# A change to a kernel

A Trainium2 kernel in raw Bass. Each change is traced through the code before it is run; then its result is given, and at the end why.

## The inputs

From the reference program:

~~~python
D_MODEL = 2048
BATCH = 1
SEQ = 256
DEPTH = 2
N_MIXERS = 2
N_ATTN_LAYERS = (DEPTH + 1) // 2
N_REC_LAYERS = DEPTH // 2
N_HEADS = 16
HEAD_DIM = D_MODEL // N_HEADS
MOBA_BLOCK = 256
MOBA_TOPK = 3
Q_CHUNK = 32
NUM_BUCKETS = 32
MAX_DISTANCE = 4096
D_RNN = D_MODEL
N_GATE_BLOCKS = 16
GATE_BLOCK = D_RNN // N_GATE_BLOCKS
CONV_WIDTH = 4
LRU_C = 8.0
D_FF = 4 * D_MODEL
EPS = 1e-6
kernel_name = "moba_rglru_interleaved_trunk"
_drawn_inputs = setup_inputs
def setup_inputs(seed: int = 0) -> dict:
    key = jax.random.key(seed)
    ks = jax.random.split(key, 20)
    f32 = jnp.float32
    nrm = lambda k, shape, s: jax.random.normal(k, shape, f32) * s
    u = jax.random.uniform(ks[13], (N_REC_LAYERS, D_RNN), f32, 0.9, 0.999)
    a0 = u ** (1.0 / LRU_C)
    lam = jnp.log(a0) - jnp.log1p(-a0)
    return {
        "x": nrm(ks[0], (BATCH, SEQ, D_MODEL), 1.0),
        "rel_bias": nrm(ks[1], (NUM_BUCKETS, N_HEADS), 0.5),
        "mix_norm": 1.0 + nrm(ks[2], (DEPTH, D_MODEL), 0.02),
        "mlp_norm": 1.0 + nrm(ks[3], (DEPTH, D_MODEL), 0.02),
        "final_norm": 1.0 + nrm(ks[4], (D_MODEL,), 0.02),
        "attn_w_qkv": nrm(ks[5], (N_ATTN_LAYERS, D_MODEL, 3 * N_HEADS * HEAD_DIM), D_MODEL ** -0.5),
        "attn_w_o": nrm(ks[6], (N_ATTN_LAYERS, N_HEADS * HEAD_DIM, D_MODEL), D_MODEL ** -0.5),
        "rec_w_in": nrm(ks[7], (N_REC_LAYERS, D_MODEL, 2 * D_RNN), D_MODEL ** -0.5),
        "rec_conv_w": nrm(ks[8], (N_REC_LAYERS, CONV_WIDTH, D_RNN), CONV_WIDTH ** -0.5),
        "rec_conv_b": nrm(ks[9], (N_REC_LAYERS, D_RNN), 0.01),
        "rec_w_rg": nrm(ks[10], (N_REC_LAYERS, N_GATE_BLOCKS, GATE_BLOCK, GATE_BLOCK), GATE_BLOCK ** -0.5),
        "rec_b_rg": nrm(ks[11], (N_REC_LAYERS, D_RNN), 0.01),
        "rec_w_ig": nrm(ks[12], (N_REC_LAYERS, N_GATE_BLOCKS, GATE_BLOCK, GATE_BLOCK), GATE_BLOCK ** -0.5),
        "rec_b_ig": nrm(ks[14], (N_REC_LAYERS, D_RNN), 0.01),
        "rec_lambda": lam,
        "rec_w_out": nrm(ks[15], (N_REC_LAYERS, D_RNN, D_MODEL), D_RNN ** -0.5),
        "mlp_w1": nrm(ks[16], (DEPTH, D_MODEL, D_FF), D_MODEL ** -0.5),
        "mlp_w2": nrm(ks[17], (DEPTH, D_FF, D_MODEL), D_FF ** -0.5),
    }
def setup_inputs(seed=0):
    import zlib
    import numpy as np
    out = dict(_drawn_inputs(seed))
    spreads = {}
    factors = {'mix_norm': 3.576,
     'final_norm': 23.732,
     'rec_conv_b': 19.404,
     'rec_b_rg': 169.377,
     'rec_b_ig': 31.142,
     'mlp_norm': 5.136}
    for name, (base, spread) in spreads.items():
        noise = np.random.default_rng([zlib.crc32(name.encode()), seed]).standard_normal(out[name].shape)
        drawn = base * np.exp(spread * noise) if base else spread * noise
        out[name] = __import__('jax').numpy.asarray(drawn.astype(out[name].dtype))
    for name, factor in factors.items():
        out[name] = (out[name] * factor).astype(out[name].dtype)
    return out
~~~

## The kernel

This version passes the check below. Parts that the changes do not touch are left out, as marked.

~~~python
import math
from contextlib import ExitStack
import numpy as np
import concourse.bass as bass
from concourse import mybir
P = 128
SEQ, D, HEADS, HD, DFF = 256, 2048, 16, 128, 8192
TT = SEQ // P
NB = 512
KT = D // P
UNITS = D // NB
PIECE_KT = 2
# ... lines 13 to 17 left out
AHEAD = 3
QUARTERS = DFF // D
# ... lines 20 to 22 left out
SCALE = HD ** -0.5
# ... lines 24 to 27 left out
(V_MIX0, V_MIX1, V_MLP0, V_MLP1, V_CB, V_BR, V_BI, V_LAM, V_W0) = range(9)
# ... lines 29 to 39 left out
def count_uses():
    read, fulls = [0] * 8, [0] * 8
    uses = {}
    def part(keys, iterations=1):
        here, here_full = [0] * 8, [0] * 8
        for key, bank, accumulator in keys:
            uses[key] = [bank, read[bank] + here[bank], 0, fulls[bank] + here_full[bank], 0]
            here[bank] += 1
            here_full[bank] += not accumulator
        for key, bank, _ in keys:
            if iterations > 1:
                uses[key][2], uses[key][4] = here[bank], here_full[bank]
        for b in range(8):
            read[b] += here[b] * iterations
            fulls[b] += here_full[b] * iterations
# ... lines 55 to 58 left out
    def x_blocks(name):
        return [((name, r), 4 + r % 4, False) for r in range(KT // 2)]
# ... lines 61 to 63 left out
    def residual(name, extra):
# ... lines 65 to 67 left out
        return keys + [((name, "xT", r), 6 + r % 2, False) for r in range(KT // 2)]
    def mlp(name):
# ... lines 70 to 72 left out
        for u in range(UNITS):
            keys += acc((name, "w2", u), 2 * (u % 2))
        return keys
    def qkv(name, attn):
        return acc((name, "q"), 0) + acc((name, "k"), 2) + attn + acc((name, "v"), 4) + \
            pair((name, "qT"), 6) + pair((name, "kT"), 6)
# ... lines 79 to 85 stand in the diff
    part(mlp("mlp0"), QUARTERS)
    part(x_blocks("x1") + acc(("xr0",), 0))
    part(rec("") + acc(("xr",), 0), UNITS - 1)
    part(rec("3") + residual("out", []))
    part(mlp("mlp1"), QUARTERS)
    return uses
USES = count_uses()
PARTS = [("qkv0", 3, 1), ("qkv", 3, HEADS // GH - 1), ("o", UNITS, 1), ("mlp0", 2 * UNITS, QUARTERS),
         ("xr0", 1, 1), ("rec", 2, UNITS - 1), ("gate3", 1, 1), ("out", UNITS, 1),
         ("mlp1", 2 * UNITS, QUARTERS)]
# ... lines 96 to 100 left out
SPLIT0 = {"x0": (0, 0), "attn": (8, 2), "attn3": (14, 0), "o": (16, 0), "mlp0": (24, 8), "x1": (56, 0),
          "": (64, 1), "3": (67, 0), "out": (68, 0), "mlp1": (76, 8)}
SQUARED0 = {"mlp0": (0, 4), "mlp1": (16, 4)}
# ... lines 104 to 116 left out
REC_STEPS = {
# ... lines 118 to 127 left out
def trunk(nc, x, rel_bias, mix_norm, mlp_norm, final_norm, attn_w_qkv, attn_w_o, rec_w_in, rec_conv_w,
# ... lines 129 to 135 left out
    def sem(name):
        return ctx.enter_context(nc.semaphore(name))
    xs = sb("xs", [P, TT, D])
    xT_hi, xT_lo = (sb(f"xT_{w}", [P, KT, SEQ], f32r) for w in ("hi", "lo"))
    hT_hi, hT_lo = (sb(f"hT_{w}", [P, KT, SEQ], f32r) for w in ("hi", "lo"))
    raw = sb("raw", [P, RAW_SLOTS, CHUNK_KT, NB])
    w_hi, w_lo = (sb(f"w_{w}", [P, HL_SLOTS, PIECE_KT, NB], f32r) for w in ("hi", "lo"))
    nat = sb("nat", [P, 2, TT, NB])
    junk = sb("junk", [P, NB], bf16)
    ident = sb("ident", [P, P])
    vecs = sb("vecs", [P, NVEC, KT])
    gvec = sb("gvec", [P, NVEC - GV0, GH])
    poly = sb("poly", [P, 5, KT])
# ... lines 149 to 156 left out
    rows96 = sb("rows96", [96, 2, P])
# ... lines 158 to 162 left out
    qT, kT, V = tile_of(0, GH, SEQ), tile_of(1024, GH, SEQ), tile_of(2048, TT, NB)
# ... lines 164 to 169 left out
    gate_w = tile_of(8208, 2 * GH, P)
    gain = tile_of(0, D)
    bank = [ctx.enter_context(nc.psum_tensor(f"bank{b}", [P, NB], f32)) for b in range(8)]
    bank_full = [sem(f"bank_full{b}") for b in range(8)]
    bank_read = [sem(f"bank_read{b}") for b in range(8)]
    dist_dram = nc.dram_tensor("dist_dram", (HEADS, P, 384), f32, kind="Internal").ap()
# ... lines 176 to 182 stand in the diff
    dist_stored = sem("dist_stored")
    bias_loaded = sem("bias_loaded")
    raw_full = [sem(f"raw_full{s}") for s in range(RAW_SLOTS)]
    hi_split = sem("hi_split")
    lo_split = sem("lo_split")
    used = sem("used")
# ... lines 189 to 197 left out
    vecs_ready = sem("vecs_ready")
# ... lines 199 to 218 left out
    def of(key):
        return bank[USES[key][0]]
# ... lines 221 to 223 left out
    def taken(eng, key, i=0):
        b, n, step, _, _ = USES[key]
        eng.wait_ge(bank_read[b], number((n + 1, step), i))
# ... lines 227 to 230 left out
    def piece_no(part, j, i, more=0):
        return number((PIECE0[part] + j + more, PER_LOOP[part]), i)
    def fills(ins, key):
        ins.then_inc(bank_full[USES[key][0]], 1)
    def reads(ins, key):
        ins.then_inc(bank_read[USES[key][0]], 1)
    class Order:
# ... lines 238 to 246 left out
        def link(self, ins):
            self.n += 1
            ins.then_inc(self.done, 1)
            self.eng.wait_ge(self.done, number((self.base + self.n, self.step), self.i))
    block = ctx.enter_context(nc.Block())
    @block.sync
    def _(sp):
        def chunk(part, j, i, src):
            c = PIECE0[part] // 2 + j
            if c >= RAW_SLOTS:
                sp.wait_ge(lo_split, piece_no(part, 2 * j, i, 2 - 2 * RAW_SLOTS))
            sp.dma_start(raw[:, c % RAW_SLOTS, :, :], src).then_inc(raw_full[c % RAW_SLOTS], 16)
        def unit(part, u, i, w, col, q=None, between=None):
            w = w.rearrange("(q c k p) n -> q c p k n", c=CPU_, k=CHUNK_KT, p=P)
            for c in range(CPU_):
                chunk(part, u * CPU_ + c, i, w[0 if q is None else q, c, :, :, bass.ds(col, NB)])
                if between:
                    between(c)
        def load_x(b):
            sp.dma_start(xs[:, :, b * NB:(b + 1) * NB], x_rows[:, :, b * NB:(b + 1) * NB])\
              .then_inc(x_loaded[b], 16)
        def projection_loads(part, w):
            for t in range(0, UNITS * PPU, 2):
# ... lines 270 to 279 stand in the diff
        projection_loads("o", attn_w_o[0])
        def mlp_loads(part, layer):
            with sp.Fori(0, QUARTERS) as i:
                for u in range(UNITS):
                    unit(part, u, i, mlp_w1[layer], i * D + u * NB)
                for u in range(UNITS):
                    unit(part, UNITS + u, i, mlp_w2[layer], u * NB, q=i)
        mlp_loads("mlp0", 0)
        unit("xr0", 0, 0, rec_w_in[0], 0)
        with sp.Fori(0, UNITS - 1) as i:
            unit("rec", 0, i, rec_w_in[0], i * NB + D)
            unit("rec", 1, i, rec_w_in[0], i * NB + NB)
        unit("gate3", 0, 0, rec_w_in[0], D + (UNITS - 1) * NB)
        projection_loads("out", rec_w_out[0])
        mlp_loads("mlp1", 1)
        for b in (3, 0, 2, 1):
            sp.wait_ge(y_out[b], 1)
            sp.dma_start(out_rows[:, :, b * NB:(b + 1) * NB], xs[:, :, b * NB:(b + 1) * NB])\
              .then_inc(stored, 16)
        sp.wait_ge(stored, 16 * UNITS)
    @block.gpsimd
    def _(pool):
        order = Order(pool, pool_order)
        order.link(pool.memset(ident[:, :], 0.0))
        pool.affine_select(out=ident[:, :], in_=ident[:, :], compare_op=ALU.not_equal, fill=1.0, base=0,
                           pattern=[[-1, P]], channel_multiplier=1).then_inc(ident_ready, 1)
        pool.wait_ge(rb_loaded, 16)
        pool.memset(by_dist[:, SEQ:384], MASKED)
        for b, first, end in bucket_runs():
            last = pool.tensor_copy(by_dist[:, SEQ - end:SEQ - first],
                                    rbT[:, b:b + 1].to_broadcast([HEADS, end - first]))
# ... lines 311 to 327 left out
        pool.dma_start(gain, bass.AP(final_norm.tensor, 0, [[0, P], [1, D]])).then_inc(gain_loaded, 16)
    @block.scalar
    def _(act):
        order = Order(act, act_order)
        def split_hi(part, j, i):
            p = PIECE0[part] + j
            if part == "mlp1" and isinstance(i, int) and j >= PER_LOOP[part]:
                return
            c = p // 2
            if p % 2 == 0:
                act.wait_ge(raw_full[c % RAW_SLOTS],
                            number((16 * (c // RAW_SLOTS + 1), 2 * PER_LOOP[part]), i))
            if p >= HL_SLOTS:
                act.wait_ge(used, piece_no(part, j, i, 1 - HL_SLOTS))
            k = p % 2 * PIECE_KT
            act.activation(w_hi[:, p % HL_SLOTS, :, :], raw[:, c % RAW_SLOTS, k:k + PIECE_KT, :], ACT.Copy)\
               .then_inc(hi_split, 1)
        def evacuate(part, u, key, norm, i, to):
            act.wait_ge(used, piece_no(part, (u + 1) * PPU, i))
            act.wait_ge(rstd_ready, norm + 1)
            for t in range(TT):
                reads(act.activation(to[:, t, :], of((*key, t))[:, :], ACT.Copy,
                                     scale=rstd[:, norm, t:t + 1]), (*key, t))
        def hi_gained(key, r, vec, i=0):
            full(act, key, i)
            for kk in range(2):
                k = 2 * r + kk
                last = act.activation(xT_hi[:, k, :], of(key)[:, kk * SEQ:(kk + 1) * SEQ], ACT.Copy,
                                      scale=vecs[:, vec, k:k + 1])
            last.then_inc(hi_taken, 1)
        def sum_squares(norm, b):
            for t in range(TT):
                n = (norm * UNITS + b) * TT + t
                if n:
                    act.wait_ge(sums_ready, n)
                act.activation(junk[:, :], xs[:, t, b * NB:(b + 1) * NB], ACT.Square,
                               accum_out=sums[:, norm, t, b:b + 1]).then_inc(sums_ready, 1)
        def root_mean(norm):
# ... lines 366 to 393 stand in the diff
            for step in steps:
                what, h = step[0], int(step[1])
                if what == "E":
                    act.wait_ge(logits_ready, number((HEAD0[name][0] + h + 1, HEAD0[name][1]), i))
                    for t, (a, b) in enumerate(((0, P), (P, 384))):
# ... lines 399 to 401 left out
                if what == "C":
                    full(act, (name, "PT", h), i)
                    reads(act.activation(probsT[:, h, :], of((name, "PT", h))[:, 0:384], ACT.Copy),
                          (name, "PT", h))
                if what == "A":
# ... lines 407 to 409 left out
                    act.activation(hT_hi[:, bass.ds(g * GH + 2 * h, 2), :],
                                   of(key)[:, :].rearrange("p (a b) -> p a b", a=2), ACT.Copy)\
                       .then_inc(hi_taken, 1)
        def qkv_part(part, i):
            for t in range(3 * PPU):
                split_hi(part, t + AHEAD, i)
                if part == "qkv0":
                    start_steps(t)
                else:
                    attention_steps(LOOP_STEPS["act"].get(t, []), "attn", i)
# ... lines 420 to 425 left out
        qkv_part("qkv0", 0)
        with act.Fori(0, HEADS // GH - 1) as i:
            qkv_part("qkv", i)
        def after_block(name, u, norm, vec):
            for r in (2 * u, 2 * u + 1):
                hi_gained((name, "xT", r), r, vec)
            sum_squares(norm, u)
        def projection(name, norm, vec, steps):
            for t in range(UNITS * PPU):
                split_hi(name, t + AHEAD, 0)
                steps(t)
                if t - 3 in DONE:
                    after_block(name, DONE.index(t - 3), norm, vec)
            after_block(name, UNITS - 1, norm, vec)
            root_mean(norm)
        projection("o", 1, V_MLP0, lambda t: attention_steps(TAIL_STEPS["act"].get(t, []), "attn3", 0))
        def mlp_quarter(part, i, norm_after, final):
            for t in range(2 * UNITS * PPU):
                split_hi(part, t + AHEAD, i)
                u, k = divmod(t, PPU)
                if k == PPU - 1 and u < UNITS:
                    taken(act, (part, "w1", u, 1), i)
                    act.activation(nat[:, u % 2, :, :], nat[:, u % 2, :, :], ACT.Square).then_inc(squared, 1)
                if k == 2 and 1 <= u <= UNITS:
                    for r in range(2):
                        key = (part, "hT", u - 1, r)
                        full(act, key, i)
                        act.activation(hT_hi[:, 4 * (u - 1) + 2 * r:4 * (u - 1) + 2 * r + 2, :],
                                       of(key)[:, :].rearrange("p (a b) -> p a b", a=2), ACT.Copy)\
                           .then_inc(hi_taken, 1)
                if final and k == 1 and u > UNITS:
                    taken(act, (part, "w2", u - 1 - UNITS, 1), i)
                    sum_squares(norm_after, u - 1 - UNITS)
        def mlp(part, norm_after):
            with act.Fori(0, QUARTERS - 1) as i:
# ... lines 461 to 474 stand in the diff
                evacuate("xr0", 0, ("xr0",), 2, 0, nat[:, 0, :, :])
        def gv(vec, c):
            return gvec[:, vec - GV0, c:c + 1]
        def rec_steps(steps, tail, i):
            for step in steps:
                if step == "pad":
                    for r in range(2):
                        full(act, ("xrT" + tail, r), i)
                        reads(act.activation(xpad[:, 2 * r:2 * r + 2, PAD:],
                                             of(("xrT" + tail, r))[:, :].rearrange("p (a b) -> p a b", a=2),
                                             ACT.Copy), ("xrT" + tail, r))
                if step == "tanh_r":
                    for c in range(GH):
                        full(act, ("ri" + tail, c), i)
                        last = act.activation(t_r[:, c, :], of(("ri" + tail, c))[:, 0:SEQ], ACT.Tanh,
                                              scale=0.5, bias=gv(V_BR, c))
                    order.link(last)
                if step == "tanh_i":
                    for c in range(GH):
                        reads(act.activation(t_i[:, c, :], of(("ri" + tail, c))[:, SEQ:2 * SEQ], ACT.Tanh,
                                             scale=0.5, bias=gv(V_BI, c)), ("ri" + tail, c))
# ... lines 496 to 511 left out
                if step == "g_copy":
                    for r in range(2):
                        full(act, ("gT" + tail, r), i)
                        act.activation(g_t[:, 2 * r:2 * r + 2, :],
                                       of(("gT" + tail, r))[:, :].rearrange("p (a b) -> p a b", a=2), ACT.Copy)
                if step == "g_square":
                    for r in range(2):
                        reads(act.activation(g_2[:, 2 * r:2 * r + 2, :],
                                             of(("gT" + tail, r))[:, :].rearrange("p (a b) -> p a b", a=2),
# ... lines 521 to 524 left out
                if step == "y_hi":
                    act.wait_ge(y_ready, number((GROUP0[tail][0] + 1, GROUP0[tail][1]), i))
                    g = UNITS - 1 if tail else i
                    act.activation(hT_hi[:, bass.ds(g * GH, GH), :], g_t[:, :, :], ACT.Copy)\
                       .then_inc(hi_taken, 1)
        with act.Fori(0, UNITS - 1) as i:
# ... lines 531 to 539 stand in the diff
            rec_steps(REC_STEPS["act"].get(t, []), "3", 0)
        projection("out", 3, V_MLP1, lambda t: rec_steps(REC_STEPS["act"].get(t + PPU, []), "3", 0))
        mlp("mlp1", 4)
        act.activation(poly[:, 0, 0:1], eps[:, :], ACT.Sqrt)
        taken(act, ("mlp1", "w2", UNITS - 1, 1), QUARTERS - 1)
        sum_squares(4, UNITS - 1)
        root_mean(4)
        act.wait_ge(rstd_ready, 5)
        act.wait_ge(gained, UNITS - 1)
        for b in (0, 1):
            for t in range(TT):
                last = act.activation(xs[:, t, b * NB:(b + 1) * NB], xs[:, t, b * NB:(b + 1) * NB], ACT.Copy,
# ... lines 552 to 554 left out
    def _(dve):
        order = Order(dve, dve_order)
        def split_lo(part, j, i):
            p = PIECE0[part] + j
            if part == "mlp1" and isinstance(i, int) and j >= PER_LOOP[part]:
                return
            k = p % 2 * PIECE_KT
            dve.wait_ge(hi_split, piece_no(part, j, i, 1))
            dve.tensor_tensor(w_lo[:, p % HL_SLOTS, :, :], raw[:, p // 2 % RAW_SLOTS, k:k + PIECE_KT, :],
                              w_hi[:, p % HL_SLOTS, :, :].bitcast(f32), ALU.subtract).then_inc(lo_split, 1)
        def lo_gained(key, r, vec, split, i=0):
            dve.wait_ge(hi_taken, split + 1)
            for kk in range(2):
                k = 2 * r + kk
                last = dve.scalar_tensor_tensor(xT_lo[:, k, :], of(key)[:, kk * SEQ:(kk + 1) * SEQ],
                                                vecs[:, vec, k:k + 1], xT_hi[:, k, :].bitcast(f32),
                                                ALU.mult, ALU.subtract)
            reads(last, key)
        def lo_plain(key, k, split, i):
            dve.wait_ge(hi_taken, split)
            reads(dve.tensor_tensor(hT_lo[:, k, :], of(key)[:, :].rearrange("p (a b) -> p a b", a=2),
# ... lines 576 to 578 left out
            dve.reduce_sum(ssum[:, norm, :], sums[:, norm, :, :], AX.X).then_inc(ssum_ready, 1)
            dve.wait_ge(rms_ready, norm + 1)
            dve.reciprocal(rstd[:, norm, :], rms[:, norm, :]).then_inc(rstd_ready, 1)
        def add_to_x(part, pieces, key, b, i):
            dve.wait_ge(used, piece_no(part, pieces, i))
            for t in range(TT):
# ... lines 585 to 614 stand in the diff
                order.link(dve.tensor_scalar(z, e, 2.0, None, ALU.add))
                order.link(dve.reciprocal(p, z))
                order.link(dve.tensor_tensor(z, e, p, ALU.mult))
                order.link(dve.tensor_tensor(z2, z, z, ALU.mult))
                order.link(dve.tensor_scalar(p, z2, 1.0 / 17, None, ALU.mult))
                for n in range(7, 0, -1):
                    order.link(dve.scalar_tensor_tensor(p, p, 1.0 / (2 * n + 1), z2, ALU.add, ALU.mult))
                order.link(dve.scalar_tensor_tensor(p, p, 1.0, z, ALU.add, ALU.mult))
                order.link(dve.tensor_scalar(low, lam, 0.0, 2.0, ALU.min, ALU.mult))
                order.link(dve.scalar_tensor_tensor(vecs[:, V_L2, :], p, -4.0, low, ALU.mult, ALU.add))
                order.link(dve.tensor_scalar(vecs[:, V_L4, :], vecs[:, V_L2, :], 2.0, None, ALU.mult))
        def attention_steps(steps, name, i):
            split = SPLIT0[name]
            g = i if name == "attn" else HEADS // GH - 1
            for step in steps:
                what, h = step[0], int(step[1])
                parts = ((0, P), (P, 384))
                if what == "L":
                    key = (name, "S", h)
                    full(dve, key, i)
                    dve.scalar_tensor_tensor(probs[:, h, 0:P], of(key)[:, 0:P], SCALE,
                                             bias[:, g * GH + h, P:SEQ], ALU.mult, ALU.add)
                    ins = dve.scalar_tensor_tensor(probs[:, h, P:384], of(key)[:, P:384], SCALE,
                                                   bias[:, g * GH + h, :], ALU.mult, ALU.add)
                    reads(ins, key)
                    taken(dve, key, i)
# ... lines 641 to 644 left out
                if what == "N":
                    dve.wait_ge(exp_done, number((HEAD0[name][0] + h + 1, HEAD0[name][1]), i))
                    order.link(dve.reciprocal(stat[:, 2, h, :], stat[:, 1, h, :]))
                    for t, (a, b) in enumerate(parts):
                        last = dve.tensor_scalar(probs[:, h, a:b], probs[:, h, a:b], stat[:, 2, h, t:t + 1],
                                                 None, ALU.mult)
# ... lines 651 to 654 left out
        def copy_heads(key, to, i):
            for r in range(2):
                full(dve, (*key, r), i)
                reads(dve.tensor_copy(to[:, 2 * r:2 * r + 2, :],
                                      of((*key, r))[:, :].rearrange("p (a b) -> p a b", a=2)), (*key, r))
        def qkv_part(part, i):
            for t in range(3 * PPU):
                split_lo(part, t + AHEAD, i)
                if part == "qkv0":
                    start_steps(t)
                else:
                    attention_steps(LOOP_STEPS["dve"].get(t, []), "attn", i)
# ... lines 667 to 670 left out
        qkv_part("qkv0", 0)
        dve.wait_ge(bias_loaded, 16)
        with dve.Fori(0, HEADS // GH - 1) as i:
            order.enter(GH, i)
            qkv_part("qkv", i)
            order.leave(HEADS // GH - 1)
        def projection(name, norm, vec, steps):
            for t in range(UNITS * PPU):
                split_lo(name, t + AHEAD, 0)
                steps(t)
                if t - 3 in DONE:
                    u = DONE.index(t - 3)
                    for r in (2 * u, 2 * u + 1):
                        lo_gained((name, "xT", r), r, vec, SPLIT0[name][0] + r)
# ... lines 685 to 687 left out
            for r in (KT // 2 - 2, KT // 2 - 1):
                lo_gained((name, "xT", r), r, vec, SPLIT0[name][0] + r)
            inverse_rms(norm)
        projection("o", 1, V_MLP0, lambda t: attention_steps(TAIL_STEPS["dve"].get(t, []), "attn3", 0))
        def mlp_quarter(part, norm, i, final=False):
            for t in range(2 * UNITS * PPU):
                split_lo(part, t + AHEAD, i)
                u, k = divmod(t, PPU)
                if k == 2 and 1 <= u <= UNITS:
                    for r in range(2):
                        n = 2 * (u - 1) + r
                        lo_plain((part, "hT", u - 1, r), slice(2 * n, 2 * n + 2),
                                 number((SPLIT0[part][0] + n + 1, SPLIT0[part][1]), i), i)
                if k == PPU - 1 and u < UNITS:
                    dve.wait_ge(used, piece_no(part, (u + 1) * PPU, i))
                    dve.wait_ge(rstd_ready, norm + 1)
                    for b in range(TT):
                        key = (part, "w1", u, b)
                        reads(dve.tensor_scalar(nat[:, u % 2, b, :], of(key)[:, :], rstd[:, norm, b:b + 1],
                                                0.0, ALU.mult, ALU.max), key)
                if k == PPU - 1 and u >= UNITS:
                    add_to_x(part, t + 1, (part, "w2", u - UNITS), u - UNITS, i)
                if final and k == 3 and u > UNITS:
# ... lines 711 to 713 left out
                    for n in range(TT):
                        last = dve.tensor_tensor(xs[:, n, b * NB:(b + 1) * NB], xs[:, n, b * NB:(b + 1) * NB],
                                                 gain[:, b * NB:(b + 1) * NB], ALU.mult)
                    last.then_inc(gained, 1)
        def mlp(part, norm):
            with dve.Fori(0, QUARTERS - 1) as i:
# ... lines 720 to 735 stand in the diff
            return gvec[:, vec - GV0, c:c + 1]
        def rec_steps(steps, tail, i):
            g = UNITS - 1 if tail else i
            n = GROUP0[tail]
            for step in steps:
                if step == "conv0":
                    order.link(dve.tensor_copy(gvec[:, :, :], vecs[:, GV0:NVEC, bass.ds(g * GH, GH)]))
                    taken(dve, ("xrT" + tail, 1), i)
                    for c in range(GH):
                        last = dve.tensor_scalar(xc[:, c, :], xpad[:, c, PAD:], gv(V_W0 + PAD, c), gv(V_CB, c),
                                                 ALU.mult, ALU.add)
                    order.link(last)
                if step in ("conv1", "conv2", "conv3"):
                    j = PAD - int(step[4])
                    for c in range(GH):
                        last = dve.scalar_tensor_tensor(xc[:, c, :], xpad[:, c, j:j + SEQ], gv(V_W0 + j, c),
                                                        xc[:, c, :], ALU.mult, ALU.add)
                    if j:
                        order.link(last)
                    else:
                        last.then_inc(conv_done, 1)
                if step == "u":
                    taken(dve, ("ri" + tail, GH - 1), i)
                    order.link(dve.scalar_tensor_tensor(t_i[:, :, :], t_i[:, :, :], 1.0, xc[:, :, :],
                                                        ALU.add, ALU.mult))
                if step == "a":
                    dve.wait_ge(root_done, number((n[0] + 1, n[1]), i))
                    order.link(dve.scalar_tensor_tensor(t_r[:, :, :], e_a[:, :, :], 1.0, t_r[:, :, :],
                                                        ALU.add, ALU.mult))
                    order.link(dve.tensor_scalar(t_r[:, :, :], t_r[:, :, :], 1.0, None, ALU.add))
                if step == "b":
                    order.link(dve.scalar_tensor_tensor(e_a[:, :, :], e_a[:, :, :], 1.0, root[:, :, :],
                                                        ALU.add, ALU.mult))
                    order.link(dve.tensor_tensor(e_a[:, :, :], e_a[:, :, :], t_i[:, :, :], ALU.mult))
                if step == "scan":
                    for c in range(GH):
                        last = dve.tensor_tensor_scan(root[:, c, :], t_r[:, c, :], e_a[:, c, :], 0.0,
                                                      ALU.mult, ALU.add)
                    order.link(last)
                if step == "g_poly":
                    taken(dve, ("gT" + tail, 1), i)
                    dve.scalar_tensor_tensor(g_2[:, :, :], g_2[:, :, :], 1.0, g_t[:, :, :], ALU.add, ALU.mult)\
                       .then_inc(g_poly_done, 1)
                if step == "gelu":
                    dve.wait_ge(g_tanh_done, number((n[0] + 1, n[1]), i))
                    order.link(dve.scalar_tensor_tensor(g_t[:, :, :], g_2[:, :, :], 1.0, g_t[:, :, :],
                                                        ALU.add, ALU.mult))
                if step == "y":
                    dve.scalar_tensor_tensor(g_t[:, :, :], root[:, :, :], 0.25, g_t[:, :, :],
                                             ALU.mult, ALU.mult).then_inc(y_ready, 1)
                if step == "y_lo":
                    dve.wait_ge(hi_taken, number((SPLIT0[tail][0] + 1, SPLIT0[tail][1]), i))
# ... lines 788 to 790 left out
        with dve.Fori(0, UNITS - 1) as i:
# ... lines 792 to 795 left out
            order.leave(UNITS - 1)
        for t in range(PPU):
            split_lo("gate3", t + AHEAD, 0)
            rec_steps(REC_STEPS["dve"].get(t, []), "3", 0)
        projection("out", 3, V_MLP1, lambda t: rec_steps(REC_STEPS["dve"].get(t + PPU, []), "3", 0))
# ... lines 801 to 804 left out
        for t in range(TT):
            last = dve.scalar_tensor_tensor(xs[:, t, b * NB:], xs[:, t, b * NB:], rstd[:, 4, t:t + 1],
                                            gain[:, b * NB:], ALU.mult, ALU.mult)
        last.then_inc(y_out[b], 1)
        dve.wait_ge(gained, UNITS - 1)
        for t in range(TT):
            last = dve.tensor_scalar(xs[:, t, 2 * NB:3 * NB], xs[:, t, 2 * NB:3 * NB], rstd[:, 4, t:t + 1],
                                     None, ALU.mult)
        last.then_inc(y_out[2], 1)
    @block.tensor
    def _(pe):
        def piece(part, j, i, key, lhs, before=None, k0=None):
# ... lines 817 to 824 left out
            for kk in range(PIECE_KT):
                k = k0 * PIECE_KT + kk
                wh, wl = w_hi[:, p % HL_SLOTS, kk, :], w_lo[:, p % HL_SLOTS, kk, :]
                for t in range(TT):
                    o, rows = of((*key, t))[:, :], slice(t * P, (t + 1) * P)
                    pe.matmul(o, hi[:, k, rows], wh, start=k == 0, stop=False)
                    pe.matmul(o, hi[:, k, rows], wl, start=False, stop=False)
                    last = pe.matmul(o, lo[:, k, rows], wh, start=False, stop=k == KT - 1)
            last.then_inc(used, 1)
        def x_block(key, r):
            free(pe, key)
            for kk in range(2):
                for t in range(TT):
                    k = 2 * r + kk
                    last = pe.transpose(of(key)[:, kk * SEQ + t * P:kk * SEQ + (t + 1) * P],
                                        xs[:, t, k * P:(k + 1) * P], ident[:, :])
            fills(last, key)
        def nat_block(key, slot, i):
            for r in range(2):
                free(pe, (*key, r), i)
                for kk in range(2):
                    for t in range(TT):
                        k = 2 * r + kk
                        last = pe.transpose(of((*key, r))[:, kk * SEQ + t * P:kk * SEQ + (t + 1) * P],
                                            nat[:, slot, t, k * P:(k + 1) * P], ident[:, :])
# ... lines 850 to 863 stand in the diff
                key = (name, {"S": "S", "T": "PT", "V": "PV"}[what], h)
                o = of(key)
                free(pe, key, i)
                if what == "S":
                    pe.matmul(o[:, 0:P], qT[:, h, 0:P], kT[:, h, 0:P], start=True, stop=True)
                    fills(pe.matmul(o[:, P:384], qT[:, h, P:SEQ], kT[:, h, :], start=True, stop=True), key)
                if what == "T":
                    pe.wait_ge(probs_ready, number((HEAD0[name][0] + h + 1, HEAD0[name][1]), i))
                    for n in range(3):
                        last = pe.transpose(o[:, n * P:(n + 1) * P], probs[:, h, n * P:(n + 1) * P], ident[:, :])
                    fills(last, key)
                if what == "V":
                    for n in range(2):
                        head = 2 * h + n
                        taken(pe, (name, "PT", head), i)
# ... lines 879 to 881 left out
                        last = pe.matmul(o[:, n * SEQ + P:(n + 1) * SEQ], V[:, 1, cols],
                                         probsT[:, head, SEQ:384], start=False, stop=True)
                    fills(last, key)
        def qkv_part(part, i, before=None):
            for t in range(3 * PPU):
                u = t // PPU
# ... lines 888 to 895 stand in the diff
                if t == 2 * PPU + 2:
                    taken(pe, (part, "k", 1), i)
                    nat_block((part, "kT"), 1, i)
        qkv_part("qkv0", 0, lambda k: taken(pe, ("x0", k)))
        with pe.Fori(0, HEADS // GH - 1) as i:
            qkv_part("qkv", i)
        def projection(name, steps, before):
            for t in range(UNITS * PPU):
# ... lines 904 to 906 left out
                if t - 2 in DONE:
                    u = DONE.index(t - 2)
                    taken(pe, (name, "acc", u, 1))
                    for r in (2 * u, 2 * u + 1):
                        x_block((name, "xT", r), r)
            taken(pe, (name, "acc", UNITS - 1, 1))
            for r in (KT // 2 - 2, KT // 2 - 1):
                x_block((name, "xT", r), r)
        def o_left(k):
            if k >= PPU - 2:
                taken(pe, ("attn3", "PV", k - (PPU - 2)))
            elif k == 0:
                taken(pe, ("attn", "PV", 1), HEADS // GH - 2)
                taken(pe, ("attn", "PV", 0), HEADS // GH - 2)
        attention_steps(TAIL_STEPS["pe"][-1], "attn3", 0)
        projection("o", lambda t: attention_steps(TAIL_STEPS["pe"].get(t, []), "attn3", 0), o_left)
        def mlp(part, source):
            with pe.Fori(0, QUARTERS) as i:
                for t in range(2 * UNITS * PPU):
                    u, k = divmod(t, PPU)
                    if u < UNITS:
                        piece(part, t, i, (part, "w1", u), xT,
                              (lambda k: taken(pe, (source, "xT", k))) if u == 0 else None)
                    else:
                        piece(part, t, i, (part, "w2", u - UNITS), hT,
                              (lambda k: taken(pe, (part, "hT", k // 2, k % 2), i)) if u == UNITS else None)
                    if k == 1 and 1 <= u <= UNITS:
# ... lines 934 to 949 stand in the diff
                if step == "xrT":
                    staged()
                    nat_block(("xrT" + tail,), 0, i)
                if step == "ri":
                    pe.wait_ge(gate_w_loaded, number((32 * (n[0] + 1), 32 * n[1]), i))
                    pe.wait_ge(conv_done, number((n[0] + 1, n[1]), i))
                    for c in range(GH):
                        key = ("ri" + tail, c)
                        free(pe, key, i)
                        for m in range(2):
                            last = pe.matmul(of(key)[:, m * SEQ:(m + 1) * SEQ], gate_w[:, m * GH + c, :],
                                             xc[:, c, :], start=True, stop=True)
                        fills(last, key)
                if step == "gT":
                    taken(pe, ("gate" + tail, 1), i)
                    nat_block(("gT" + tail,), 1, i)
        with pe.Fori(0, UNITS - 1) as i:
            for t in range(2 * PPU):
                piece("rec", t, i, ("gate",) if t < PPU else ("xr",), xT)
                rec_steps(REC_STEPS["pe"].get(t, []), "", i,
                          lambda: pe.wait_ge(bank_read[1], number((USES[("xr0", 1)][1] + 1, 1), i)))
        for t in range(PPU):
            piece("gate3", t, 0, ("gate3",), xT)
            rec_steps(REC_STEPS["pe"].get(t, []), "3", 0, lambda: taken(pe, ("xr", 1), UNITS - 2))
# ... lines 974 to 976 left out
        projection("out", lambda t: rec_steps(REC_STEPS["pe"].get(t + PPU, []), "3", 0, None), y_left)
        mlp("mlp1", "out")
    ctx.close()
_OUT = ((1, SEQ, D), "float32")
def kernel(**inputs):
    import concourse.bacc as _bacc
    from concourse.bass_utils import run_bass_kernel_spmd as _run
    names = ["x", "rel_bias", "mix_norm", "mlp_norm", "final_norm", "attn_w_qkv", "attn_w_o", "rec_w_in",
# ... lines 985 to 996 left out
~~~

## The check

Each version is built for the chip and then run in the instruction-level simulator with its race detector on. The run must end, and the outputs must be finite and agree with the reference within bounds. A version can fail by a data race, a semaphore race, a deadlock, NaN or inf, wrong values, a read of memory that it has not written, or a refusal by the build. The simulator fills memory that was never written with NaN and refuses most reads of bytes that still belong to an earlier tile.

## Change 1, to the kernel above

~~~diff
--- before.py
+++ after.py
@@ -79,7 +79,7 @@
     def rec(tail):
         return acc(("gate" + tail,), 2) + pair(("xrT" + tail,), 4) + \
             [(("ri" + tail, c), b, False) for c, b in enumerate((6, 7, 4, 5))] + pair(("gT" + tail,), 6)
-    part([(("vecs", 0), 0, False), (("vecs", 1), 1, False)] + x_blocks("x0"))
+    part([(("vecs", 0), 0, False), (("vecs", 1), 2, False)] + x_blocks("x0"))
     part(qkv("qkv0", []))
     part(qkv("qkv", attention("attn")), HEADS // GH - 1)
     part(residual("o", attention("attn3")))
@@ -176,7 +176,7 @@
     x_rows = x[0].rearrange("(t p) d -> p t d", p=P)
     out_rows = out[0].rearrange("(t p) d -> p t d", p=P)
     x_loaded = [sem(f"x_loaded{b}") for b in range(UNITS)]
-    vecs_loaded = sem("vecs_loaded")
+    vecs_loaded = [sem("vecs_loaded0"), sem("vecs_loaded1")]
     ident_ready = sem("ident_ready")
     rb_loaded = sem("rb_loaded")
     dist_ready = sem("dist_ready")
@@ -270,10 +270,10 @@
                 u, k = PROJECTION[t]
                 chunk(part, t // 2, 0, w.rearrange("(c k p) n -> c p k n", k=CHUNK_KT, p=P)
                       [k // 2, :, :, u * NB:(u + 1) * NB])
+        sp.dma_start(rows96[0:32, 0, :], mix_norm.rearrange("l (c p) -> (l c) p", p=P)).then_inc(vecs_loaded[0], 16)
         load_x(0)
-        load_x(1)
         for n in range(3):
-            unit("qkv0", n, 0, attn_w_qkv[0], n * D, between=(lambda c: c < 2 and load_x(2 + c)) if n == 0 else None)
+            unit("qkv0", n, 0, attn_w_qkv[0], n * D, between=(lambda c: c < 3 and load_x(1 + c)) if n == 0 else None)
         with sp.Fori(0, HEADS // GH - 1) as i:
             for n in range(3):
                 unit("qkv", n, i, attn_w_qkv[0], i * NB + (n * D + NB))
@@ -366,28 +366,33 @@
             act.wait_ge(ssum_ready, norm + 1)
             act.activation(rms[:, norm, :], ssum[:, norm, :], ACT.Sqrt, scale=1.0 / D, bias=eps[:, :])\
                .then_inc(rms_ready, 1)
-        act.dma_start(rows96[0:32, 0, :], mix_norm.rearrange("l (c p) -> (l c) p", p=P)).then_inc(vecs_loaded, 16)
-        act.dma_start(rows96[32:64, 0, :], mlp_norm.rearrange("l (c p) -> (l c) p", p=P)).then_inc(vecs_loaded, 16)
+        act.dma_start(rows96[32:64, 0, :], mlp_norm.rearrange("l (c p) -> (l c) p", p=P))\
+           .then_inc(vecs_loaded[0], 16)
         for n, v in ((4, rec_conv_b), (5, rec_b_rg), (6, rec_b_ig), (7, rec_lambda)):
             act.dma_start(rows96[n % 6 * KT:(n % 6 + 1) * KT, n // 6, :], v[0].rearrange("(c p) -> c p", p=P))\
-               .then_inc(vecs_loaded, 16)
+               .then_inc(vecs_loaded[n // 6], 16)
         act.dma_start(rows96[32:96, 1, :], rec_conv_w[0].rearrange("j (c p) -> (j c) p", p=P))\
-           .then_inc(vecs_loaded, 16)
+           .then_inc(vecs_loaded[1], 16)
         act.dma_start(rbT[:, :], rel_bias.rearrange("b h -> h b")).then_inc(rb_loaded, 16)
+        act.wait_ge(ident_ready, 1)
+        act.activation(junk[:, 0:1], ident[:, 0:1], ACT.Copy)
         act.wait_ge(vecs_ready, 1)
-        for r in range(4):
-            hi_gained(("x0", r), r, V_MIX0)
-            if r < AHEAD:
-                split_hi("qkv0", r, 0)
+        def left_hi(name, vec, t):
+            for r in (2 * t + 2, 2 * t + 3):
+                if r < KT // 2:
+                    hi_gained((name, r), r, vec)
+        left_hi("x0", V_MIX0, -1)
+        for j in range(AHEAD):
+            split_hi("qkv0", j, 0)
         def start_steps(t):
-            if t < 2:
-                for r in (4 + 2 * t, 5 + 2 * t):
-                    hi_gained(("x0", r), r, V_MIX0)
-            if 2 <= t < 2 + UNITS:
-                act.wait_ge(x_loaded[t - 2], 16)
-                sum_squares(0, t - 2)
+            left_hi("x0", V_MIX0, t)
+            if t in (3, 4):
+                for b in (2 * t - 6, 2 * t - 5):
+                    act.wait_ge(x_loaded[b], 16)
+                    sum_squares(0, b)
+            if t == 5:
+                root_mean(0)
             if t == 6:
-                root_mean(0)
                 act.wait_ge(min_ready, 1)
                 act.activation(poly[:, 1, :], poly[:, 0, :], ACT.Exp).then_inc(expl_ready, 1)
         def attention_steps(steps, name, i):
@@ -461,14 +466,11 @@
                 mlp_quarter(part, i, norm_after, False)
             mlp_quarter(part, QUARTERS - 1, norm_after, True)
         mlp("mlp0", 2)
-        for r in range(4):
-            hi_gained(("x1", r), r, V_MIX1)
+        left_hi("x1", V_MIX1, -1)
         for t in range(PPU):
             split_hi("xr0", t + AHEAD, 0)
-            if t < 2:
-                for r in (4 + 2 * t, 5 + 2 * t):
-                    hi_gained(("x1", r), r, V_MIX1)
-            if t == 2:
+            left_hi("x1", V_MIX1, t)
+            if t == 3:
                 sum_squares(2, UNITS - 1)
                 root_mean(2)
             if t == PPU - 1:
@@ -531,9 +533,9 @@
             order.enter(REC_LINKS_ACT, i)
             for t in range(2 * PPU):
                 split_hi("rec", t + AHEAD, i)
-                rec_steps(REC_STEPS["act"].get(t, []), "", i)
                 if t == 2 * PPU - 1:
                     evacuate("rec", 1, ("xr",), 2, i, nat[:, 0, :, :])
+                rec_steps(REC_STEPS["act"].get(t, []), "", i)
             order.leave(UNITS - 1)
         for t in range(PPU):
             split_hi("gate3", t + AHEAD, 0)
@@ -585,30 +587,31 @@
                 reads(dve.tensor_tensor(xs[:, t, b * NB:(b + 1) * NB], of((*key, t))[:, :],
                                         xs[:, t, b * NB:(b + 1) * NB], ALU.add), (*key, t))
         dve.memset(eps[:, :], EPS)
-        for n in range(2):
+        def take_vecs(n):
             full(dve, ("vecs", n))
-            ins = dve.tensor_copy(vecs[:, 6 * n:6 * n + 6, :],
-                                  of(("vecs", n))[:, 0:96].rearrange("p (a b) -> p a b", a=6))
-            reads(ins, ("vecs", n))
-        taken(dve, ("vecs", 1))
-        dve.tensor_scalar(vecs[:, V_BR:V_BI + 1, :], vecs[:, V_BR:V_BI + 1, :], 0.5, None, ALU.mult)\
-           .then_inc(vecs_ready, 1)
-        def lo_x0(r):
-            lo_gained(("x0", r), r, V_MIX0, SPLIT0["x0"][0] + r)
-        for r in range(4):
-            lo_x0(r)
-            if r < AHEAD:
-                split_lo("qkv0", r, 0)
+            reads(dve.tensor_copy(vecs[:, 6 * n:6 * n + 6, :],
+                                  of(("vecs", n))[:, 0:96].rearrange("p (a b) -> p a b", a=6)), ("vecs", n))
+        def left_lo(name, vec, t):
+            for r in (2 * t + 2, 2 * t + 3):
+                if r < KT // 2:
+                    lo_gained((name, r), r, vec, SPLIT0[name][0] + r)
+        take_vecs(0)
+        taken(dve, ("vecs", 0))
+        dve.tensor_scalar(vecs[:, V_BR, :], vecs[:, V_BR, :], 0.5, None, ALU.mult).then_inc(vecs_ready, 1)
+        left_lo("x0", V_MIX0, -1)
+        for j in range(AHEAD):
+            split_lo("qkv0", j, 0)
         lam, low, e, z, z2, p = vecs[:, V_LAM, :], poly[:, 0, :], poly[:, 1, :], poly[:, 2, :], \
             poly[:, 3, :], poly[:, 4, :]
         def start_steps(t):
-            if t < 2:
-                lo_x0(4 + 2 * t)
-                lo_x0(5 + 2 * t)
-            if t == 4:
+            left_lo("x0", V_MIX0, t)
+            if t == 3:
+                take_vecs(1)
+                taken(dve, ("vecs", 1))
+                order.link(dve.tensor_scalar(vecs[:, V_BI, :], vecs[:, V_BI, :], 0.5, None, ALU.mult))
                 order.link(dve.tensor_scalar(z, lam, -1.0, None, ALU.mult))
                 dve.tensor_tensor(low, lam, z, ALU.min).then_inc(min_ready, 1)
-            if t == 6:
+            if t == 5:
                 inverse_rms(0)
             if t == PPU:
                 dve.wait_ge(expl_ready, 1)
@@ -720,16 +723,11 @@
                 mlp_quarter(part, norm, i)
             mlp_quarter(part, norm, QUARTERS - 1, part == "mlp1")
         mlp("mlp0", 1)
-        def lo_x1(r):
-            lo_gained(("x1", r), r, V_MIX1, SPLIT0["x1"][0] + r)
-        for r in range(4):
-            lo_x1(r)
+        left_lo("x1", V_MIX1, -1)
         for t in range(PPU):
             split_lo("xr0", t + AHEAD, 0)
-            if t < 2:
-                lo_x1(4 + 2 * t)
-                lo_x1(5 + 2 * t)
-            if t == 2:
+            left_lo("x1", V_MIX1, t)
+            if t == 3:
                 dve.memset(xpad[:, :, 0:PAD], 0.0)
                 inverse_rms(2)
         def gv(vec, c):
@@ -850,14 +848,19 @@
                 fills(last, (*key, r))
         xT, hT = (xT_hi, xT_lo), (hT_hi, hT_lo)
         pe.wait_ge(ident_ready, 1)
-        pe.wait_ge(vecs_loaded, 16 * 7)
-        for n in range(2):
+        def turn_vecs(n, loads):
+            pe.wait_ge(vecs_loaded[n], 16 * loads)
             fills(pe.transpose(of(("vecs", n))[:, 0:96], rows96[:, n, :], ident[0:96, 0:96]), ("vecs", n))
-        def x0_blocks(first, end):
-            for r in range(first, end):
-                pe.wait_ge(x_loaded[r * 2 * P // NB], 16)
-                x_block(("x0", r), r)
-        x0_blocks(0, 4)
+        def left_blocks(name, t):
+            for r in (2 * t + 2, 2 * t + 3):
+                if r < KT // 2:
+                    if name == "x0":
+                        pe.wait_ge(x_loaded[r // 2], 16)
+                    else:
+                        taken(pe, ("mlp0", "w2", r // 2, 1), QUARTERS - 1)
+                    x_block((name, r), r)
+        turn_vecs(0, 4)
+        left_blocks("x0", -1)
         def attention_steps(steps, name, i):
             for step in steps:
                 what, h = step[0], int(step[1])
@@ -888,8 +891,10 @@
                 piece(part, t, i, (part, "qkv"[u]), xT, before if u == 0 else None)
                 if part == "qkv":
                     attention_steps(LOOP_STEPS["pe"].get(t, []), "attn", i)
-                elif t < 2:
-                    x0_blocks(4 + 2 * t, 6 + 2 * t)
+                else:
+                    left_blocks("x0", t)
+                    if t == 2:
+                        turn_vecs(1, 3)
                 if t == 2 * PPU - 3:
                     taken(pe, (part, "q", 1), i)
                     nat_block((part, "qT"), 0, i)
@@ -934,16 +939,10 @@
                         pe.wait_ge(squared, number((SQUARED0[part][0] + u, SQUARED0[part][1]), i))
                         nat_block((part, "hT", u - 1), (u - 1) % 2, i)
         mlp("mlp0", "o")
-        def x1_block(r):
-            taken(pe, ("mlp0", "w2", r // 2, 1), QUARTERS - 1)
-            x_block(("x1", r), r)
-        for r in range(4):
-            x1_block(r)
+        left_blocks("x1", -1)
         for t in range(PPU):
             piece("xr0", t, 0, ("xr0",), xT, lambda k: taken(pe, ("x1", k)))
-            if t < 2:
-                x1_block(4 + 2 * t)
-                x1_block(5 + 2 * t)
+            left_blocks("x1", t)
         def rec_steps(steps, tail, i, staged):
             n = GROUP0[tail]
             for step in steps:
~~~

### Trace

1. The hunks, in order.
   - `rec`/`part`: key `("vecs", 1)` moves from bank 1 to bank 2.
   - `vecs_loaded` becomes two semaphores.
   - SP: the `mix_norm` load moves here, and `load_x(1)` moves behind the first weight chunk.
   - ACT start: loads split over two semaphores; a copy `ident` to `junk`; `left_hi` takes two x0 blocks per step; `sum_squares(0, b)` at t = 3, 4; `root_mean(0)` at t = 5.
   - ACT x1: the same pacing, with sums at t = 3.
   - ACT `rec`: `evacuate` goes before `rec_steps` at t = 15.
   - DVE start: `take_vecs(0)` early, `take_vecs(1)` at t = 3, `V_BR` and `V_BI` halved separately, `inverse_rms(0)` at t = 5.
   - DVE x1: `left_lo`, with the memset and `inverse_rms(2)` at t = 3.
   - PE: `turn_vecs`, `left_blocks`, vecs 1 transposed at t = 2, x1 blocks paced.

2. Are the load counts right? Semaphore 0 gets `mix_norm` (rows 0:32), `mlp_norm` (32:64), n = 4 (64:80) and n = 5 (80:96): four DMAs, 64. `turn_vecs(0, 4)` waits for 64. Semaphore 1 gets n = 6 (0:16), n = 7 (16:32) and `rec_conv_w` (32:96): three, 48. `turn_vecs(1, 3)` waits for 48. Each waits for the whole total, so the order in which the SP and ACT DMAs complete does not matter. All 96 rows of each slot are written first.

3. Does the vecs 1 transpose break an open group? At PE t = 2 the q accumulation is open in banks 0 and 1. The transpose goes to bank 2, which had no earlier use. The Trainium skill's PSUM page says that bits are cleared per bank and quadrant, so q keeps its bits. Bank 2's next user is `acc((name, "k"), 2)` from t = 8 (PPU = 8). `count_uses` now gives it one earlier read, which `take_vecs(1)` supplies. Bank 0 has one earlier read, bank 1 none; the staged wait takes `USES[("xr0", 1)][1] + 1` from the same table. Piece's own `free` line is left out.

4. x0 by hand. Before the loop PE makes r = 0, 1 in banks 4, 5. ACT waits `vecs_ready`, writes hi 0, 1, then splits 0, 1, 2. DVE writes lo 0, 1 with hi_taken 1, 2. PE piece 0 needs r = 0. After it come r = 2, 3 (banks 6, 7) with `x_loaded[1]`. Piece 1 needs r = 1, already there. Piece 2 needs r = 2, from ACT and DVE at t = 0, each after split 3. PE t = 1 makes r = 4, 5 in banks 4, 5, whose reads of r = 0, 1 are done. PE t = 2 makes r = 6, 7 in banks 6, 7 after lo 2, 3. Piece 7 needs r = 7, from step t = 2. At t = 3 the range is 8, 9 and is skipped. All eight are made once, in the order that `SPLIT0["x0"] = (0, 0)` counts.

5. Can the slots close a cycle? HL_SLOTS is left out. With four, ACT's split 3 waits for nothing and split 4 waits for used 1, piece 0, whose inputs precede the loop. Split 6 at t = 3 waits for used 3, piece 2, whose r = 2 came from t = 0. With three slots split 3 would wait for used 1 and split 4 for used 2; pieces 0 and 1 need only r = 0, 1. No cycle in either case.

6. SP: chunks per unit are 16 / 4 = 4 if CHUNK_KT is two pieces, as `c = p // 2` implies. `between` runs for c = 0, 1, 2 and loads x blocks 1, 2, 3. A chunk that waits on `lo_split` asks for pieces that PE's x block 0 and the x loads already issued allow. Each x load is counted on its own semaphore; `r // 2` equals the old `r * 256 // 512`.

7. The junk write: `act.activation(junk[:, 0:1], ident[:, 0:1], ACT.Copy)` signals nothing, and the first Square has n = 0, so no wait of its own. Is the second write to junk unordered? The next hi_gained raises hi_taken behind the copy on ACT. DVE's lo 0 waits for it and frees bank 4, PE's block 4 waits for that, and ACT's `full` of r = 4 at t = 1 follows. The Square runs at t = 3. This leans on ACT's queue, which the Trainium skill's tensor-engine page calls strict FIFO, as hi_gained's single increment for two writes also does. The ident read waits for `ident_ready`.

8. vecs contents. `take_vecs(0)` writes vectors 0 to 5, then `taken` waits for its completion before `V_BR` (5) is halved. `vecs_ready` on the halving covers ACT's gains, and lo_gained reads vecs only after hi_taken. `take_vecs(1)` writes 6 to 11 while ACT reads vector 0: disjoint. `taken(dve, ("vecs", 1))` precedes halving `V_BI` (6) and reading `V_LAM` (7). Both biases are halved exactly once; `lam` is first read after this. z is linked before the min.

9. The waits at t = 3 to 6. DVE at t = 3 waits for PE's transpose at t = 2; PE there needs only x blocks and loads beyond the splits of piece 2, which ACT and DVE make before the loop. `min_ready` rises at DVE t = 3, before ACT's wait at t = 6. Squares run b = 0, 1 at t = 3 and 2, 3 at t = 4, in the sums_ready order. At t = 5 ACT does split 8 and then waits for ssum; DVE does lo split 8, sums, then waits for rms. ACT's split comes first, so neither blocks the other. eps is set before `vecs_ready`.

10. Order links: DVE gains one start link. `link` counts with self.n; `enter` and `leave` are left out, though no printed constant counts start links.

11. x1: r = 6, 7 now come at t = 2, each behind `taken(pe, ("mlp0", "w2", 3, 1), 3)`. ACT's square of block 3 at t = 3 follows the full of r = 7, so DVE's add is complete. PE piece k finds r = k as in step 4; xT's old readers, the w1 pieces, precede the transposes on PE. `inverse_rms(2)` at DVE t = 3 meets `root_mean(2)` at ACT t = 3, both after their splits. rstd is ready before evacuate at t = 7. The xpad memset touches only `0:PAD`, while pad writes `PAD:`.

12. Evacuate before steps at t = 15: it waits for used through piece 15 of this trip. Would PE need ACT's t = 15 step before piece 15? PE runs its t = 15 steps after piece 15, but its steps up to 14 come earlier, and the REC_STEPS lines are left out, so this cannot be traced. Evacuate reads banks 0, 1 and writes nat slot 0; no printed rec step of ACT reads nat. The printed steps read banks 4 to 7. nat 0's reader xrT precedes pad's full. No link is in evacuate, so the order numbers stay.

13. No fault was found. The riskiest new access is the vecs 1 transpose amid an open q group, closed by bank 2 and by `taken(dve, ("vecs", 1))`. The remaining doubt is the unseen step table behind step 12. The forecast is that the check will be passed.

Verdict before the run: it passes the check (chance of passing: 87 in 100).

### Result

The version passed the check.

## Why change 1 passed

A near version deadlocked:

~~~text
DeadlockException: Deadlock detected!
simulate(): machine quiescent with 21 timeline(s) still parked — deadlock:
  core 0 I-2959: parked on SemWait { wait: SyncWait { sync_type: semaphore, id: 134, ant_name: Some("hi_taken"), wait_mode: sem_ge_imm, wait_value: Some(3), wait_reg: None }, receive_overhead_ns: 7 }
  core 0 I-4907: parked on SemWait { wait: SyncWait { sync_type: semaphore, id: 109, ant_name: Some("bank_read1"), wait_mode: sem_ge_imm, wait_value: Some(1), wait_reg: None }, receive_overhead_ns: 12 }
[cut]
~~~

From that version to this one:

~~~diff
--- before.py
+++ after.py
@@ -80,5 +80,5 @@
         return acc(("gate" + tail,), 2) + pair(("xrT" + tail,), 4) + \
             [(("ri" + tail, c), b, False) for c, b in enumerate((6, 7, 4, 5))] + pair(("gT" + tail,), 6)
-    part([(("vecs", 0), 0, False), (("vecs", 1), 1, False)] + x_blocks("x0"))
+    part([(("vecs", 0), 0, False), (("vecs", 1), 2, False)] + x_blocks("x0"))
     part(qkv("qkv0", []))
     part(qkv("qkv", attention("attn")), HEADS // GH - 1)
~~~

The riskiest spot is the second vector transpose, because `turn_vecs(1, 3)` now stands after `piece` at t = 2 of the q unit. `count_uses` makes a bank's next user wait for all earlier reads of that bank, and q accumulates in banks 0 and 1.

In the near version `("vecs", 1)` sat in bank 1. The first q matmul into that bank therefore had to wait for `bank_read1` to reach 1. Only `take_vecs(1)` gives that read, after a transpose that stands later in the same TensorE stream. This is the park on `bank_read1` with value 1.

`left_blocks("x0", 0)` also follows piece 0, so block r = 2 is never made and `hi_taken` stays at 2. The park on `hi_taken` 3 is likely VectorE's `lo_gained` for r = 2. The message names the semaphores, not the lines.

With `(("vecs", 1), 2, False)` q's bank 1 has no earlier read to wait for. Bank 2's next user is k at t = 8, and its read comes from VectorE at t = 3, which needs nothing from k. The old kernel could use bank 1 because its loop `for n in range(2):` made both transposes before any piece. The deciding rule comes from the code: `USES` turns table order into waits bank by bank, so among the users of one bank the issue order must agree with it.

On a chip. No chip run of this version is shown, and a pass in the simulator leaves that open.

The trace in hindsight. The forecast was right. Step 3 decided it: bank 2 is untouched before the transpose, k at t = 8 is its next user, and `take_vecs(1)` supplies the read. It also records that bank 1 has no earlier read, though it asks about cleared bits and does not spell out the self-wait that bank 1 would cause. Step 9 adds that the transpose "needs only x blocks and loads" beyond the splits of piece 2.

Step 3 rested on the left-out `free` line of `piece`, step 5 on the left-out HL_SLOTS, step 6 on CHUNK_KT, step 10 on `enter` and `leave`, and step 12 on `REC_STEPS`. The pass settles these for the checker, step 12's open doubt included.

To carry over. When a producer moves later in an engine's stream while bank waits are counted from a table, check that no earlier instruction of that stream uses the same bank and waits for the read of what the producer has yet to write.
